# A change to a kernel

A Trainium2 kernel in raw Bass for eight cores. Each change is traced through the code before it is run; then its result is given, and at the end why.

## The inputs

From the reference program:

~~~python
D_MODEL = 2048
BATCH = 4
SEQ = 2048
DEPTH = 1
DEC_BATCH = 128
DEC_SEQ = 4
PAST_LEN = 16384
MIX_WIDTH = D_MODEL
C_CONV = MIX_WIDTH // 2
C_POOL = MIX_WIDTH - C_CONV
CONV_HEADS = 8
CONV_HEAD_DIM = C_CONV // CONV_HEADS
CONV_WIDTH = 31
POOL_WINDOWS = (2, 4, 8, 16)
N_POOL_GROUPS = len(POOL_WINDOWS)
POOL_GROUP = C_POOL // N_POOL_GROUPS
MAX_WINDOW = max(POOL_WINDOWS)
D_FF = 4 * D_MODEL
N_META = 16
EPS = 1e-6
def setup_inputs(seed: int = 0) -> dict:
    key = jax.random.key(seed)
    ks = jax.random.split(key, 20)
    f32 = jnp.float32
    n = lambda k, s, sc: jax.random.normal(k, s, f32) * sc
    return {
        "x_prompt": n(ks[0], (BATCH, SEQ, D_MODEL), 1.0),
        "x_sample": n(ks[1], (DEC_BATCH, DEC_SEQ, D_MODEL), 1.0),
        "state_conv": n(ks[2], (DEPTH, DEC_BATCH, CONV_WIDTH - 1, C_CONV), 0.5),
        "state_pool": n(ks[3], (DEPTH, DEC_BATCH, MAX_WINDOW - 1, C_POOL), 1.0),
        "meta_tokens": n(ks[4], (N_META, D_MODEL), 1.0),
        "norm_mix_g": 1.0 + n(ks[5], (DEPTH, D_MODEL), 0.02),
        "w_in": n(ks[6], (DEPTH, D_MODEL, 2 * C_CONV + C_POOL), D_MODEL ** -0.5),
        "w_dw": n(ks[7], (DEPTH, CONV_WIDTH, C_CONV), CONV_WIDTH ** -0.5),
        "b_dw": n(ks[8], (DEPTH, C_CONV), 0.02),
        "conv_ln_g": 1.0 + n(ks[9], (DEPTH, C_CONV), 0.02),
        "conv_ln_b": n(ks[10], (DEPTH, C_CONV), 0.02),
        "w_pool": n(ks[11], (DEPTH, N_POOL_GROUPS, POOL_GROUP, POOL_GROUP), POOL_GROUP ** -0.5),
        "pool_scale": 1.0 + n(ks[12], (DEPTH, C_POOL), 0.1),
        "w_out": n(ks[13], (DEPTH, C_CONV + C_POOL, D_MODEL), (C_CONV + C_POOL) ** -0.5),
        "norm_ffn_g": 1.0 + n(ks[14], (DEPTH, D_MODEL), 0.02),
        "w_up": n(ks[15], (DEPTH, D_MODEL, D_FF), D_MODEL ** -0.5),
        "w_down": n(ks[16], (DEPTH, D_FF, D_MODEL), D_FF ** -0.5),
        "final_norm_g": 1.0 + n(ks[17], (D_MODEL,), 0.02),
    }
~~~

## The kernel

This version passes the check below. Parts that the changes do not touch are left out, as marked.

~~~python
import contextlib
import numpy as np
import concourse.bass as bass
import concourse.mybir as mybir
from concourse.bass_utils import run_bass_kernel_spmd
F32 = mybir.dt.float32
BF16 = mybir.dt.bfloat16
AF = mybir.ActivationFunctionType
ALU = mybir.AluOpType
D = 2048
NPR = 1024
NH = 30
NS = 64
NSEQ = 16
PC = NH + NPR
NCOL = PC + NS
NTOK = NPR + NS
CC = 1024
DFF = 8192
EPS = 1e-6
WINDOWS = (2, 4, 8, 16)
UW = 1608
RW = 1600
XW = PC + NSEQ * 19
NR = 9
ARENA_BYTES = 212800
def bc(ap, dims):
    return bass.AP(ap.tensor, ap.offset, [list(ap.ap[0])] + [list(d) for d in dims])
TB = [(0, 512), (512, 512), (1024, 94)]
TBK = [(0, 512), (512, 512), (1024, 64)]
FIRST = [("g", 0), ("a", 0), ("g", 1), ("a", 1), ("g", 2)]
MAIN = [("x", 7), ("x", 6), ("cv", 0), ("g", 3), ("ln", 0), ("a", 3), ("cv", 1), ("x", 5), ("ln", 1), ("g", 4),
        ("cv", 2), ("a", 4), ("ln", 2), ("pm", 3), ("x", 4), ("cv", 3), ("g", 5), ("ln", 3), ("a", 5), ("cv", 4), ("pm", 2), ("g", 6),
        ("ln", 4), ("a", 6), ("cv", 5), ("x", 3), ("ln", 5), ("g", 7), ("cv", 6), ("a", 7), ("ln", 6), ("x", 2), ("x", 1),
        ("cv", 7), ("x", 0), ("pm", 1), ("ln", 7), ("pm", 0)]
CHUNKS = FIRST + [("a", 2)] + [it for it in MAIN if it[0] in "gax"]
MIXED = [("a", 2, 0), ("g", 0, 2), ("a", 2, 1), ("a", 0, 2), ("g", 1, 2), ("a", 1, 2), ("g", 2, 2), ("a", 2, 2)]
ROW = {"a": 0, "g": CC, "x": 2 * CC}
GATE_ORDER = [(j, tb) for tb in range(3) for j in range(3)] + [(j, tb) for j in range(3, 8) for tb in range(3)]
def build():
    nc = bass.Bass("TRN2", target_bir_lowering=False)
    dr = lambda n, s, k="ExternalInput": nc.dram_tensor(n, s, F32, kind=k).ap()
    xs0_d = dr("xs0", [8, 128, 1024])
    xs1_d = dr("xs1", [8, 128, 1024])
    xs2_d = dr("xs2", [128, 16 * 94])
    xr_d = dr("xr", [4, 128, 4 * NTOK])
    win_d = dr("w_in", [24, 128, D])
    wout_d = dr("w_out", [16, 128, D])
    wup_d = dr("w_up", [64, 128, D])
    wdn_d = dr("w_down", [64, 128, D])
    wpool_d = dr("w_pool", [128, 4 * 2 * 256])
    gv_d = dr("gv", [128, 48])
    prm_d = dr("prm", [128, 32])
    tap_d = dr("tap", [128, 8 * 4 * 8])
    i32_d = dr("i32", [128, 32])
    uch_d = dr("uch", [8, 128, NSEQ * 34])
    xph_d = dr("xph", [8, 128, NSEQ * 19])
    sc_d = dr("sc", [NSEQ, 30, CC])
    sp_d = dr("sp", [NSEQ, 15, CC])
    y_d = dr("y", [128, 16, NTOK], "ExternalOutput")
    uo_d = dr("uo", [128, 8 * 94], "ExternalOutput")
    xo_d = dr("xo", [128, 8 * 94], "ExternalOutput")
    nch_d = dr("nch", [NSEQ, 26, CC], "ExternalOutput")
    nph_d = dr("nph", [NSEQ, 11, CC], "ExternalOutput")
    with contextlib.ExitStack() as st:
        arena = st.enter_context(nc.sbuf_tensor("arena", [128, ARENA_BYTES // 4], F32))
        psum = st.enter_context(nc.psum_tensor("psum", [128, 8, 512], F32))
        sem = lambda n: st.enter_context(nc.semaphore(n))
        def view(off, dtype, nelem):
            nb = nelem * (4 if dtype == F32 else 2)
            assert off % 4 == 0 and nb % 4 == 0 and off + nb <= ARENA_BYTES, (off, nb)
            v = arena[:, off // 4:(off + nb) // 4]
            return v if dtype == F32 else v.bitcast(dtype)
        cur = [0]
        def alloc(nbytes):
            o = cur[0]
            cur[0] += (nbytes + 31) // 32 * 32
            return o
# ... lines 79 to 82 left out
        o_xfp = alloc(8 * 94 * 4)
        o_ring = alloc(NR * 4096)
        o_ht = alloc(16 * NCOL * 2)
        o_hc = alloc(16 * NTOK * 2)
        o_p = alloc(32768 + 3 * UW * 2)
        o_z = alloc(8 * NTOK * 4 + 3 * 2048 + NTOK * 4)
        assert cur[0] <= ARENA_BYTES, cur[0]
        o_u = o_p + 32768
        o_c32 = o_z + 4 * RW * 2 + 64
        o_v = o_c32 + 2 * NTOK * 4
        o_cb = o_v + NTOK * 4
        o_wt = o_cb + 2 * NTOK * 2
        o_sig = o_wt + 2 * 2048
        assert o_sig + 2 * NCOL * 4 <= o_z + 8 * NTOK * 4 + 3 * 2048 + NTOK * 4
        onesf = view(o_onesf, F32, 128)
        onesb = view(o_onesb, BF16, 128)
        GV = view(o_gv, F32, 48).rearrange("p (k c) -> p k c", k=3)
        PRM = view(o_prm, F32, 32).rearrange("p (j k) -> p j k", j=8)
        TAP = view(o_tap, F32, 256).rearrange("p (j k) -> p j k", j=8)
        I32 = view(o_i32, F32, 32)
        EPSC = view(o_eps, F32, 1)
        WP = view(o_wp, BF16, 2048).rearrange("p (g k d) -> p g k d", g=4, k=2)
        RSB = view(o_rs, F32, NCOL)
        UFP = view(o_ufp, F32, 752).rearrange("p (j t) -> p j t", j=8)
        XFP = view(o_xfp, F32, 752).rearrange("p (j t) -> p j t", j=8)
        RING = [view(o_ring + s * 4096, BF16, D) for s in range(NR)]
        W16 = [r.rearrange("p (c e) -> p c e", c=16) for r in RING]
        W8 = [r.rearrange("p (c e) -> p c e", c=8) for r in RING]
        HT = view(o_ht, BF16, 16 * NCOL).rearrange("p (c t) -> p c t", c=16)
        H2T = view(o_ht, BF16, 16 * NTOK).rearrange("p (c t) -> p c t", c=16)
        HC = view(o_hc, BF16, 16 * NTOK).rearrange("p (c t) -> p c t", c=16)
        AT = view(o_hc, BF16, 8 * NTOK).rearrange("p (c t) -> p c t", c=8)
# ... lines 115 to 117 left out
        SQA = [view(o_z + 6016 + s * 2048, F32, 512) for s in range(4)]
        SQ2 = view(o_z + 6016 + 8192, F32, 16 * 94)
        ACCA = view(o_z + 6016 + 8192 + 6016, F32, NCOL)
        XB = [view(o_p + s * XW * 4, F32, XW) for s in range(2)]
        SAB = [view(o_p + (2 + s) * XW * 4, F32, XW) for s in range(2)]
        PD = [view(o_p + 4 * XW * 4 + s * XW * 2, BF16, XW) for s in range(4)]
        U = [view(o_u + s * UW * 2, BF16, UW) for s in range(3)]
        R = [view(o_z + q * RW * 2, BF16, RW) for q in range(4)]
        C32 = [view(o_c32 + s * NTOK * 4, F32, NTOK) for s in range(2)]
        V = view(o_v, F32, NTOK)
        CB = view(o_cb, BF16, NTOK)
        CSQ = view(o_cb + NTOK * 2, BF16, NTOK)
        WT = [view(o_wt + s * 2048, BF16, 1024).rearrange("p (q k m) -> p q k m", q=4, k=8) for s in range(2)]
        SIG = [view(o_sig + s * NCOL * 4, F32, NCOL) for s in range(2)]
        X1 = [view(o_p + d * NTOK * 4, F32, NTOK) for d in range(8)] + [view(o_z + d * NTOK * 4, F32, NTOK) for d in range(8)]
        X1Q = [view(o_p, F32, 4 * NTOK), view(o_p + 16 * NTOK, F32, 4 * NTOK), view(o_z, F32, 4 * NTOK), view(o_z + 16 * NTOK, F32, 4 * NTOK)]
        RR = [view(o_z + 8 * NTOK * 4 + s * 2048, F32, 512) for s in range(3)]
        ACC = view(o_z + 8 * NTOK * 4 + 3 * 2048, F32, NTOK)
        def bank(b, n=512):
            return psum[:, b, 0:n]
        units, RANK = {}, {}
        reader_of, count = [], {"act": 0, "dve": 0}
        def unit(name, engine):
            units[name] = len(reader_of)
            count[engine] += 1
            reader_of.append((engine, count[engine]))
            RANK[name] = count[engine]
        for kind, j in FIRST[:2]:
            unit((kind, j, 0), "dve")
        unit(("ss", 0, 0), "act")
        for kind, j in FIRST[2:]:
            unit((kind, j, 0), "dve")
        for kind, j in FIRST:
# ... lines 151 to 155 left out
        for kind, j in MAIN:
            for tb in range(3):
                if kind in "gax":
                    unit((kind, j, tb), "dve")
                if kind == "cv":
                    unit((kind, j, tb), "act")
                if kind == "ln":
                    unit(("mu", j, tb), "dve")
                    unit(("e2", j, tb), "dve")
                if kind == "pm":
                    for oc in range(2):
                        unit((kind, j, oc, tb), "act")
        WO_ORDER = [(d, tb) for d in range(14) for tb in range(3)] + [(d, tb) for tb in range(3) for d in (14, 15)]
        DN_LAST = [(d, tb) for tb in range(3) for d in range(16)]
        SS_AFTER = {(1, 1): 0, (7, 2): 1, (15, 2): 2}
        for d, tb in WO_ORDER:
            unit(("wo", d, tb), "dve")
        for g in range(8):
            for f in range(8):
                for tb in range(3):
                    if g == 0 and f == 0:
                        unit(("ss", 1, tb), "act")
                    unit(("up", g, f, tb), "dve")
            if g < 7:
                for d in range(16):
                    for tb in range(3):
                        unit(("dn", g, d, tb), "dve")
            else:
                for d, tb in DN_LAST:
                    unit(("dn", g, d, tb), "dve")
                    if (d, tb) in SS_AFTER:
                        unit(("ss", 2, SS_AFTER[(d, tb)]), "act")
        def done(name):
            return units[name] + 1
        LAST = [done((kind, j, 2)) for kind, j in CHUNKS]
        LAST += [done(("wo", d, 2)) for d in range(16)]
        for g in range(8):
            LAST += [done(("up", g, f, 2)) for f in range(8)]
            LAST += [done(("dn", g, 2 * i + 1, 2)) for i in range(8)]
        BLK_WO, BLK_UP = 24, 40
        GI = {jt: n + 1 for n, jt in enumerate(GATE_ORDER)}
        RSI = {}
        for k in range(3):
            for tb in range(3):
                RSI[(k, tb)] = 3 * k + tb + 1
        s_unit = sem("unit_done")
        s_read = {"act": sem("act_read_bank"), "dve": sem("dve_read_bank")}
        s_w = [sem("w_in%d" % i) for i in range(NR)]
        s_x0 = [sem("x0_in%d" % i) for i in range(8)]
        s_x1 = [sem("x1_in%d" % i) for i in range(8)]
        s_x2 = sem("x2_in")
        s_gv, s_par, s_wp = sem("gv_in"), sem("par_in"), sem("wp_in")
        s_hist = [sem("hist_in%d" % i) for i in range(3)]
        s_xh = [sem("xhist_in%d" % i) for i in range(2)]
        s_xr = [sem("xr_in%d" % i) for i in range(4)]
        s_r = sem("r_in")
        s_const = sem("const_ready")
        s_sq, s_acc = sem("square"), sem("sum_step")
        s_hta, s_htd = sem("ht_act"), sem("ht_dve")
        s_ln0, s_rs = sem("ln_of_ss"), sem("rs_ready")
        s_sig, s_sgr = sem("sigmoid"), sem("sig_rs")
        s_u, s_xb, s_pstep, s_pool = sem("u_done"), sem("xb_done"), sem("pool_step"), sem("pool_done")
        s_wt, s_cb, s_m2 = sem("wt_ready"), sem("cb_ready"), sem("mu_sq")
        s_lv, s_rstd, s_z, s_sg, s_ct = sem("ln_v"), sem("rstd"), sem("z_ready"), sem("silu_gate"), sem("ct_ready")
        s_h2, s_at = sem("h2_ready"), sem("at_done")
        s_y, s_out, s_copy = sem("y_ready"), sem("y_out"), sem("hist_out")
        def sync_program():
            eng = nc.sync
            eng.dma_start(out=GV, in_=gv_d.rearrange("p (k c) -> p k c", k=3)).then_inc(s_gv, 16)
            for i in range(8):
                eng.dma_start(out=XS0[:, 2 * i:2 * i + 2, :], in_=xs0_d[i].rearrange("p (c t) -> p c t", c=2)).then_inc(s_x0[i], 16)
            eng.wait_ge(s_w[3], 16)
            eng.dma_start(out=XS2, in_=xs2_d.rearrange("p (c t) -> p c t", c=16)).then_inc(s_x2, 16)
            for i in range(8):
                eng.dma_start(out=XS1[:, 2 * i:2 * i + 2, :], in_=xs1_d[i].rearrange("p (c t) -> p c t", c=2)).then_inc(s_x1[i], 16)
            eng.dma_start(out=PRM, in_=prm_d.rearrange("p (j k) -> p j k", j=8)).then_inc(s_par, 16)
            eng.dma_start(out=TAP, in_=tap_d.rearrange("p (j k) -> p j k", j=8)).then_inc(s_par, 16)
            eng.dma_start(out=I32, in_=i32_d).then_inc(s_par, 16)
            def load_xhist(k):
                if k == 0:
                    eng.wait_ge(s_acc, 34)
                    eng.wait_ge(s_hta, 16)
                if k >= 2:
                    eng.wait_ge(s_pool, k - 1)
                eng.dma_start(out=XB[k % 2][:, PC:XW], in_=xph_d[7 - k]).then_inc(s_xh[k % 2], 16)
            def load_r(j):
                eng.wait_ge(s_read["dve"], max(RANK[("a", j, tb)] for tb in range(3)))
                eng.wait_ge(s_u, j + 1)
                if j >= 1:
                    eng.wait_ge(s_unit, done(("cv", j - 1, 2)))
                for q in range(4):
                    eng.dma_start(out=R[q], in_=bc(U[j % 3][32 * q:32 * q + 32, :], [[2, 4], [1, RW]])).then_inc(s_r, 16)
            load_xhist(0)
            load_xhist(1)
            load_r(0)
            for kind, j in MAIN:
                if kind == "cv" and j < 7:
                    load_r(j + 1)
                if kind == "x" and 7 - j + 1 >= 2 and j > 0:
                    load_xhist(7 - j + 1)
            eng.wait_ge(s_pool, 8)
            eng.dma_start(out=X1Q[0], in_=xr_d[0]).then_inc(s_xr[0], 16)
            eng.wait_ge(s_unit, done(("pm", 0, 1, 2)))
            eng.wait_ge(s_r, 64 * 8)
            eng.dma_start(out=X1Q[1], in_=xr_d[1]).then_inc(s_xr[1], 16)
            eng.wait_ge(s_ct, 8)
            eng.dma_start(out=X1Q[2], in_=xr_d[2]).then_inc(s_xr[2], 16)
            eng.dma_start(out=X1Q[3], in_=xr_d[3]).then_inc(s_xr[3], 16)
            eng.wait_ge(s_unit, done(("wo", 15, 2)))
            eng.dma_start(out=uo_d, in_=UFP.rearrange("p j t -> p (j t)")).then_inc(s_out, 16)
            eng.dma_start(out=xo_d, in_=XFP.rearrange("p j t -> p (j t)")).then_inc(s_out, 16)
            eng.dma_start(out=nch_d, in_=sc_d[:, 4:30, :]).then_inc(s_copy, 16)
            eng.dma_start(out=nph_d, in_=sp_d[:, 4:15, :]).then_inc(s_copy, 16)
            n_out = 2
            for tb, (c0, n) in enumerate(TBK):
                for d in range(0, 16, 2):
                    eng.wait_ge(s_y, 16 * tb + d + 2)
                    src = X1Q[d // 4].rearrange("p (d t) -> p d t", d=4)[:, d % 4:d % 4 + 2, c0:c0 + n]
                    eng.dma_start(out=y_d[:, d:d + 2, c0:c0 + n], in_=src).then_inc(s_out, 16)
                    n_out += 1
            eng.wait_ge(s_out, 16 * n_out)
            eng.wait_ge(s_copy, 32)
        def gpsimd_program():
            eng = nc.gpsimd
            def load_w(b):
                if b < BLK_WO:
                    kind, j = CHUNKS[b]
                    src = win_d[b]
                elif b < BLK_UP:
                    src = wout_d[b - BLK_WO]
                else:
                    g, i = divmod(b - BLK_UP, 16)
                    src = wup_d[8 * g + i] if i < 8 else wdn_d[8 * g + i - 8]
                if b >= NR:
                    eng.wait_ge(s_unit, LAST[b - NR])
                eng.dma_start(out=RING[b % NR], in_=src).then_inc(s_w[b % NR], 16)
            def load_hist(j):
                if j >= 3:
                    eng.wait_ge(s_r, 64 * (j - 2))
                eng.dma_start(out=U[j % 3][:, PC:PC + NSEQ * 34], in_=uch_d[j]).then_inc(s_hist[j % 3], 16)
            def sig_times_rs(j, tb):
                c0, n = TB[tb]
                eng.wait_ge(s_sig, GI[(j, tb)])
                eng.tensor_tensor(out=SIG[j % 2][:, c0:c0 + n], in0=SIG[j % 2][:, c0:c0 + n], in1=RSB[:, c0:c0 + n], op=ALU.mult
                                  ).then_inc(s_sgr, 1)
# ... lines 301 to 324 left out
            for n in range(6):
                load_w(NR + n)
            n = 6
            for kind, j in MAIN:
# ... lines 329 to 331 left out
                if kind in "gax":
                    load_w(NR + n)
                    n += 1
                if kind == "cv" and j + 3 < 8:
                    load_hist(j + 3)
            for b in range(NR + n, 168):
                load_w(b)
        def tensor_program():
            eng = nc.tensor
            def begin(name):
                n = units[name]
                if n >= 8:
                    engine, rank = reader_of[n - 8]
                    eng.wait_ge(s_read[engine], rank)
                return n % 8
            def weights(b):
                eng.wait_ge(s_w[b % NR], 16 * (b // NR + 1))
                return b % NR
            def proj(name, slot, tb):
                c0, n = TB[tb]
                b = begin(name)
                for c in range(16):
                    ins = eng.matmul(bank(b, n), W16[slot][:, c, :], HT[:, c, c0:c0 + n], start=(c == 0), stop=(c == 15))
                ins.then_inc(s_unit, 1)
            def sum_squares(k, tb, src, steps):
                c0, n = (TBK if k else TB)[tb]
                b = begin(("ss", k, tb))
                eng.wait_ge(s_acc, steps)
                eng.matmul(bank(b, n), onesf, src[:, c0:c0 + n], start=True, stop=True).then_inc(s_unit, 1)
            eng.wait_ge(s_const, 6)
            slot = weights(0)
            b = begin((FIRST[0][0], FIRST[0][1], 0))
            for c in range(16):
                if c % 2 == 0:
                    eng.wait_ge(s_hta, c // 2 + 1)
                else:
                    eng.wait_ge(s_htd, c // 2 + 1)
                ins = eng.matmul(bank(b), W16[slot][:, c, :], HT[:, c, 0:512], start=(c == 0), stop=(c == 15))
            ins.then_inc(s_unit, 1)
            for n in range(1, 5):
                kind, j = FIRST[n]
                proj((kind, j, 0), weights(n), 0)
                if n == 1:
                    sum_squares(0, 0, ACCA, 15)
            for c in range(16):
                if c % 2 == 0:
                    eng.wait_ge(s_hta, 8 + c // 2 + 1)
                else:
                    eng.wait_ge(s_htd, 9 + c // 2 + 1)
                for n in range(5):
                    kind, j = FIRST[n]
                    b = begin((kind, j, 1)) if c == 0 else units[(kind, j, 1)] % 8
                    ins = eng.matmul(bank(b), W16[n][:, c, :], HT[:, c, 512:1024], start=(c == 0), stop=(c == 15))
                    if c == 15:
                        ins.then_inc(s_unit, 1)
            sum_squares(0, 1, ACCA, 34)
            sum_squares(0, 2, ACCA, 34)
            slot = weights(5)
            for name in MIXED:
                proj(name, CHUNKS.index(name[:2]), name[2])
            def conv(j):
                eng.wait_ge(s_wt, j + 1)
                eng.wait_ge(s_r, 64 * (j + 1))
                for tb, (c0, n) in enumerate(TBK):
                    b = begin(("cv", j, tb))
                    for k in range(8):
                        o = c0 + 8 * (k // 2) + k % 2
                        for q in range(4):
                            dst = psum[32 * q:32 * q + 32, b, 0:n]
                            if tb < 2:
                                rhs = R[q][:, o:o + n]
                            else:
                                dst = dst.rearrange("p (s t) -> p s t", s=NSEQ)
                                rhs = bc(R[q][:, PC - 1024 + o:], [[34, NSEQ], [1, 4]])
                            ins = eng.matmul(dst, WT[j % 2][:, q, k, :], rhs, start=(k == 0), stop=(k == 7))
                    ins.then_inc(s_unit, 1)
            def layer_norm(j):
                eng.wait_ge(s_cb, 6 * j + 6)
                for tb, (c0, n) in enumerate(TBK):
                    b = begin(("mu", j, tb))
                    eng.matmul(bank(b, n), onesb, CB[:, c0:c0 + n], start=True, stop=True).then_inc(s_unit, 1)
                    b = begin(("e2", j, tb))
                    eng.matmul(bank(b, n), onesb, CSQ[:, c0:c0 + n], start=True, stop=True).then_inc(s_unit, 1)
            def pool_mm(gi):
                eng.wait_ge(s_wp, 16)
                eng.wait_ge(s_pool, 8 - 2 * gi)
                for tb, (c0, n) in enumerate(TBK):
                    for oc in range(2):
                        b = begin(("pm", gi, oc, tb))
                        for kc in range(2):
                            src = PD[(7 - 2 * gi - kc) % 4]
                            if tb < 2:
                                out, rhs = bank(b, n), src[:, NH + c0:NH + c0 + n]
                            else:
                                out = bank(b, n).rearrange("p (s t) -> p s t", s=NSEQ)
                                rhs = bc(src[:, PC + 15:], [[19, NSEQ], [1, 4]])
                            ins = eng.matmul(out, WP[:, gi, kc, oc * 128:(oc + 1) * 128], rhs, start=(kc == 0), stop=(kc == 1))
                        ins.then_inc(s_unit, 1)
            n = 6
            for kind, j in MAIN:
                if kind in "gax":
                    slot = weights(n)
                    n += 1
                    for tb in range(3):
                        proj((kind, j, tb), slot, tb)
                if kind == "cv":
                    conv(j)
                if kind == "ln":
                    layer_norm(j)
                if kind == "pm":
                    pool_mm(j)
            def out_part(d, tb, slot, chunks, first, last):
                c0, n = TBK[tb]
                b = begin(("wo", d, tb)) if first else units[("wo", d, tb)] % 8
                for c in chunks:
                    ins = eng.matmul(bank(b, n), W16[slot][:, c, :], HC[:, c, c0:c0 + n], start=(first and c == chunks[0]),
                                     stop=(last and c == chunks[-1]))
                if last:
                    ins.then_inc(s_unit, 1)
            eng.wait_ge(s_ct, 7)
            eng.wait_ge(s_read["act"], RANK[("pm", 1, 1, 2)])
            most = [0, 1, 2, 3, 4, 5, 6] + list(range(10, 16))
            for d in range(2):
                slot = weights(BLK_WO + d)
                for tb in range(3):
                    out_part(d, tb, slot, most, True, False)
            eng.wait_ge(s_ct, 8)
            eng.wait_ge(s_read["act"], RANK[("pm", 0, 1, 2)])
            for d in range(2):
                for tb in range(3):
                    out_part(d, tb, (BLK_WO + d) % NR, [7, 8, 9], False, True)
            for d, tb in WO_ORDER[6:]:
                out_part(d, tb, weights(BLK_WO + d) if tb == 0 else (BLK_WO + d) % NR, list(range(16)), True, True)
            for g in range(8):
                for f in range(8):
                    slot = weights(BLK_UP + 16 * g + f)
                    for tb, (c0, n) in enumerate(TBK):
                        if g == 0 and f == 0:
                            sum_squares(1, tb, ACC, ACC_STEP[(1, 15, tb)])
                            eng.wait_ge(s_h2, WO_ORDER.index((15, tb)) + 1)
                        b = begin(("up", g, f, tb))
                        for c in range(16):
                            ins = eng.matmul(bank(b, n), W16[slot][:, c, :], H2T[:, c, c0:c0 + n], start=(c == 0), stop=(c == 15))
                        ins.then_inc(s_unit, 1)
                def down(d, tb):
                    c0, n = TBK[tb]
                    slot = weights(BLK_UP + 16 * g + 8 + d // 2)
                    if d == 0:
                        eng.wait_ge(s_at, 24 * g + 21 + tb + 1)
                    b = begin(("dn", g, d, tb))
                    for f in range(8):
                        lhs = W8[slot][:, f, 128 * (d % 2):128 * (d % 2) + 128]
                        ins = eng.matmul(bank(b, n), lhs, AT[:, f, c0:c0 + n], start=(f == 0), stop=(f == 7))
                    ins.then_inc(s_unit, 1)
                if g < 7:
                    for d in range(16):
                        for tb in range(3):
                            down(d, tb)
                else:
                    for d, tb in DN_LAST:
                        down(d, tb)
# ... lines 493 to 495 left out
        ACC_STEP, SQ_STEP = {}, {}
# ... lines 497 to 504 left out
        def scalar_program():
            eng = nc.scalar
            def got(name):
                eng.wait_ge(s_unit, done(name))
                return units[name] % 8
            def rsqrt_row(k, tb):
                c0, n = (TBK if k else TB)[tb]
                i = RSI[(k, tb)]
                b = got(("ss", k, tb))
                eng.activation(out=RSB[:, c0:c0 + n], in_=bank(b, n), func=AF.Ln, scale=1.0 / D, bias=EPSC).then_inc(s_read["act"], 1)
                eng.wait_ge(s_read["act"], RANK[("ss", k, tb)])
                eng.activation(out=RSB[:, c0:c0 + n], in_=RSB[:, c0:c0 + n], func=AF.Exp, scale=-0.5).then_inc(s_rs, 1)
            def prepare(tb, src, s_in, base):
                for c in range(16):
# ... lines 519 to 522 left out
                    if c == 0:
                        dst = ACCA[:, 512 * tb:512 * tb + 512]
                    else:
                        dst = SQA[c % 4]
                        if c >= 5:
                            eng.wait_ge(s_acc, (0 if tb == 0 else 19) + c - 4)
                        elif tb == 1:
                            eng.wait_ge(s_acc, 15)
                    eng.activation(out=dst, in_=src[:, c, :], func=AF.Square).then_inc(s_sq, 1)
            def sigmoid(j, tb):
                c0, n = TB[tb]
                eng.wait_ge(s_read["dve"], RANK[("g", j, tb)])
                eng.activation(out=SIG[j % 2][:, c0:c0 + n], in_=SIG[j % 2][:, c0:c0 + n], func=AF.Sigmoid).then_inc(s_sig, 1)
            tables = lambda name: eng.preload_act_table_set(name)
            LOGEXP, SIGM = "natural_log_exp_and_others", "sigmoid_and_others"
# ... lines 538 to 557 left out
            def conv_out(j):
                bias = PRM[:, j, 0:1]
                if j >= 2:
                    eng.wait_ge(s_ct, j - 1)
                if j >= 1:
                    eng.wait_ge(s_unit, done(("e2", j - 1, 2)))
                for tb, (c0, n) in enumerate(TBK):
                    b = got(("cv", j, tb))
                    eng.activation(out=CB[:, c0:c0 + n], in_=bank(b, n), func=AF.Identity, bias=bias).then_inc(s_cb, 1)
                    eng.activation(out=CSQ[:, c0:c0 + n], in_=bank(b, n), func=AF.Square, bias=bias).then_inc(s_cb, 1)
                    eng.activation(out=C32[j % 2][:, c0:c0 + n], in_=bank(b, n), func=AF.Identity, bias=bias
                                   ).then_inc(s_read["act"], 1)
            def norm_stats(j):
                if j >= 1:
                    eng.wait_ge(s_ct, j)
                for tb, (c0, n) in enumerate(TBK):
                    b = got(("mu", j, tb))
                    eng.activation(out=V[:, c0:c0 + n], in_=bank(b, n), func=AF.Square).then_inc(s_m2, 1)
                tables(LOGEXP)
                eng.wait_ge(s_read["dve"], RANK[("e2", j, 2)])
                eng.activation(out=V, in_=V, func=AF.Ln, bias=EPSC).then_inc(s_lv, 1)
                eng.wait_ge(s_lv, j + 1)
                eng.activation(out=V, in_=V, func=AF.Exp, scale=-0.5).then_inc(s_rstd, 1)
                tables(SIGM)
            def silu_gate(j):
                eng.wait_ge(s_z, j + 1)
                eng.activation(out=V, in_=C32[j % 2], func=AF.Sigmoid, bias=PRM[:, j, 2:3]).then_inc(s_sg, 1)
            due = None
            for kind, j in MAIN:
                if kind == "g":
                    sigmoid(j, 0)
                    sigmoid(j, 1)
                if kind in "gax" and due is not None:
                    silu_gate(due)
                    due = None
                if kind == "g":
                    sigmoid(j, 2)
                if kind == "cv":
                    conv_out(j)
                if kind == "ln":
                    norm_stats(j)
                    due = j
                if kind == "pm":
                    for tb, (c0, n) in enumerate(TBK):
                        for oc in range(2):
                            b = got(("pm", j, oc, tb))
                            jo = 2 * j + oc
                            eng.activation(out=HC[:, 8 + jo, c0:c0 + n], in_=bank(b, n), func=AF.Identity, scale=PRM[:, jo, 3:4]
                                           ).then_inc(s_read["act"], 1)
            silu_gate(7)
            tables(LOGEXP)
            def square(k, d, tb):
                c0, n = TBK[tb]
                i = SQ_STEP[(k, d, tb)]
                if d == 0:
                    dst = ACC[:, c0:c0 + n]
                else:
                    dst = RR[i % 3][:, 0:n]
                    if SQ_STEP[(k, d, tb)] > 36:
                        eng.wait_ge(s_acc, ACC_BEFORE[i - 3])
                eng.activation(out=dst, in_=X1[d][:, c0:c0 + n], func=AF.Square).then_inc(s_sq, 1)
            ACC_BEFORE = {i: ACC_STEP[key] for key, i in SQ_STEP.items()}
            for d, tb in WO_ORDER:
                c0, n = TBK[tb]
                eng.wait_ge(s_read["dve"], RANK[("wo", d, tb)])
                eng.activation(out=H2T[:, d, c0:c0 + n], in_=X1[d][:, c0:c0 + n], func=AF.Identity, scale=GV[:, 1, d:d + 1]
                               ).then_inc(s_h2, 1)
                square(1, d, tb)
            for g in range(8):
                for f in range(8):
                    for tb, (c0, n) in enumerate(TBK):
                        k = 24 * g + 3 * f + tb
                        if g == 0 and f == 0:
                            rsqrt_row(1, tb)
                        eng.wait_ge(s_read["dve"], RANK[("up", g, f, tb)])
# ... lines 633 to 639 left out
        def vector_program():
            eng = nc.vector
            def got(name):
                eng.wait_ge(s_unit, done(name))
                return units[name] % 8
            acc_n = [0]
            def add_square(dst, src, i):
                eng.wait_ge(s_sq, i)
                if acc_n[0]:
                    eng.wait_ge(s_acc, acc_n[0])
                eng.tensor_tensor(out=dst, in0=dst, in1=src, op=ALU.add).then_inc(s_acc, 1)
                acc_n[0] += 1
            def prepare(tb, src, s_in, base):
                for c in range(16):
                    if tb == 1 and c == 8:
                        gate(2, 0)
                    if c % 2 == 1:
                        eng.wait_ge(s_in[c // 2], 16)
                        eng.tensor_scalar(out=HT[:, c, 512 * tb:512 * tb + 512], in0=src[:, c, :], scalar1=GV[:, 0, c:c + 1],
                                          scalar2=None, op0=ALU.mult).then_inc(s_htd, 1)
                    if c >= 1:
                        add_square(ACCA[:, 512 * tb:512 * tb + 512], SQA[c % 4], base + c + 1)
            def prepare_last():
                eng.wait_ge(s_x2, 16)
                eng.tensor_tensor(out=HT[:, :, 1024:NCOL], in0=XS2, in1=bc(GV[:, 0, :], [[1, 16], [0, 94]]), op=ALU.mult
                                  ).then_inc(s_htd, 1)
                for h in (8, 4, 2, 1):
                    eng.wait_ge(s_sq, 17)
                    eng.wait_ge(s_acc, acc_n[0])
                    dst = SQ2[:, 0:94 * h] if h > 1 else ACCA[:, 1024:NCOL]
                    eng.tensor_tensor(out=dst, in0=SQ2[:, 0:94 * h], in1=SQ2[:, 94 * h:188 * h], op=ALU.add).then_inc(s_acc, 1)
                    acc_n[0] += 1
            def gate(j, tb):
                c0, n = TB[tb]
                b = got(("g", j, tb))
                eng.wait_ge(s_rs, RSI[(0, tb)])
                if j >= 2:
                    eng.wait_ge(s_read["dve"], RANK[("a", j - 2, tb)])
                eng.tensor_tensor(out=SIG[j % 2][:, c0:c0 + n], in0=bank(b, n), in1=RSB[:, c0:c0 + n], op=ALU.mult
                                  ).then_inc(s_read["dve"], 1)
            def glu(j, tb):
# ... lines 681 to 714 left out
            def pooling(j):
# ... lines 716 to 731 left out
                if k >= 4:
                    eng.wait_ge(s_unit, done(("pm", (11 - k) // 2, 1, 2)))
                eng.scalar_tensor_tensor(out=PD[k % 4][:, NH:XW], in0=src[:, NH:XW], scalar=1.0 / w, in1=X[:, NH:XW],
                                         op0=ALU.mult, op1=ALU.subtract).then_inc(s_pool, 1)
            def taps(j):
                if j >= 2:
                    eng.wait_ge(s_unit, done(("cv", j - 2, 2)))
                eng.tensor_tensor(out=WT[j % 2].rearrange("p q k m -> p (q k) m"), in0=bc(I32, [[0, 32], [1, 32]]),
                                  in1=bc(TAP[:, j, :], [[1, 32], [0, 32]]), op=ALU.mult).then_inc(s_wt, 1)
            def centre(j):
                for tb, (c0, n) in enumerate(TBK):
                    be = got(("e2", j, tb))
                    bm = units[("mu", j, tb)] % 8
                    eng.wait_ge(s_m2, 3 * j + tb + 1)
                    eng.wait_ge(s_read["act"], RANK[("cv", j, tb)])
                    eng.tensor_tensor(out=C32[j % 2][:, c0:c0 + n], in0=C32[j % 2][:, c0:c0 + n], in1=bank(bm, n), op=ALU.subtract
                                      ).then_inc(s_read["dve"], 1)
                    eng.tensor_tensor(out=V[:, c0:c0 + n], in0=bank(be, n), in1=V[:, c0:c0 + n], op=ALU.subtract
                                      ).then_inc(s_read["dve"], 1)
            def normalise(j):
                eng.wait_ge(s_rstd, j + 1)
                eng.wait_ge(s_read["dve"], RANK[("e2", j, 2)])
                eng.scalar_tensor_tensor(out=C32[j % 2], in0=C32[j % 2], scalar=PRM[:, j, 1:2], in1=V, op0=ALU.mult, op1=ALU.mult
                                         ).then_inc(s_z, 1)
            def silu(j):
                eng.wait_ge(s_sg, j + 1)
                eng.scalar_tensor_tensor(out=HC[:, j, :], in0=C32[j % 2], scalar=PRM[:, j, 2:3], in1=V, op0=ALU.add, op1=ALU.mult
                                         ).then_inc(s_ct, 1)
            eng.wait_ge(s_gv, 16)
# ... lines 761 to 770 left out
            for kind, j, tb in MIXED:
                if kind == "g":
                    gate(j, tb)
                else:
                    glu(j, tb)
            eng.wait_ge(s_par, 48)
            taps(0)
            taps(1)
            due = None
            for kind, j in MAIN:
                if kind in "gax":
                    step = {"g": gate, "a": glu, "x": pool_in}[kind]
                    step(j, 0)
                    if due is not None:
                        normalise(due)
                    step(j, 1)
                    step(j, 2)
                    if due is not None:
                        silu(due)
                        due = None
                    if kind == "x":
                        pooling(j)
                if kind == "ln":
                    centre(j)
                    due = j
                    if j + 2 < 8:
                        taps(j + 2)
            normalise(7)
            silu(7)
            def mix_add(name, d, tb):
                c0, n = TBK[tb]
                b = got(name)
                eng.tensor_tensor(out=X1[d][:, c0:c0 + n], in0=bank(b, n), in1=X1[d][:, c0:c0 + n], op=ALU.add
                                  ).then_inc(s_read["dve"], 1)
            def take_square(k, d, tb):
                c0, n = TBK[tb]
                if d > 0:
                    i = SQ_STEP[(k, d, tb)]
                    add_square(ACC[:, c0:c0 + n], RR[i % 3][:, 0:n], i)
            for n, (d, tb) in enumerate(WO_ORDER):
                eng.wait_ge(s_xr[d // 4], 16)
                mix_add(("wo", d, tb), d, tb)
                if n >= 1:
                    take_square(1, *WO_ORDER[n - 1])
            take_square(1, *WO_ORDER[-1])
            for g in range(8):
                for f in range(8):
                    for tb, (c0, n) in enumerate(TBK):
                        k = 24 * g + 3 * f + tb
                        b = got(("up", g, f, tb))
                        if g == 0 and f == 0:
                            eng.wait_ge(s_rs, RSI[(1, tb)])
                            eng.wait_ge(s_acc, acc_n[0])
                        if k >= 3:
                            eng.wait_ge(s_at, k - 2)
                        eng.scalar_tensor_tensor(out=RR[k % 3][:, 0:n], in0=bank(b, n), scalar=0.0, in1=RSB[:, c0:c0 + n],
                                                 op0=ALU.max, op1=ALU.mult).then_inc(s_read["dve"], 1)
                if g < 7:
                    for d in range(16):
                        for tb in range(3):
                            eng.wait_ge(s_read["dve"], RANK[("dn", g - 1, d, tb) if g else ("wo", d, tb)])
                            mix_add(("dn", g, d, tb), d, tb)
            def scale_out(d, tb):
                c0, n = TBK[tb]
                eng.wait_ge(s_rs, RSI[(2, tb)])
                eng.wait_ge(s_read["dve"], RANK[("dn", 7, d, tb)])
                eng.scalar_tensor_tensor(out=X1[d][:, c0:c0 + n], in0=X1[d][:, c0:c0 + n], scalar=GV[:, 2, d:d + 1],
                                         in1=RSB[:, c0:c0 + n], op0=ALU.mult, op1=ALU.mult).then_inc(s_y, 1)
            for n, (d, tb) in enumerate(DN_LAST):
                eng.wait_ge(s_read["dve"], RANK[("dn", 6, d, tb)])
                mix_add(("dn", 7, d, tb), d, tb)
                if n >= 1:
                    take_square(2, *DN_LAST[n - 1])
                if tb == 1 and d >= 4:
                    scale_out(d - 4, 0)
                if tb == 2 and d % 4 == 3:
                    scale_out(12 + d // 4, 0)
            take_square(2, *DN_LAST[-1])
# ... lines 849 to 857 left out
_NC_CACHE = {}
def kernel(x_prompt, x_sample, state_conv, state_pool, meta_tokens, norm_mix_g, w_in, w_dw, b_dw,
# ... lines 860 to 878 left out
    for i in range(8):
        b, h = i // 2, i % 2
        if h == 0:
            halo = np.concatenate([np.zeros((NH - 16, D), np.float32), meta_tokens], axis=0)
        else:
            halo = x_prompt[b, NPR - NH:NPR]
        xin = np.concatenate([halo, x_prompt[b, h * NPR:(h + 1) * NPR], x_sample[16 * i:16 * i + 16].reshape(NS, D)], axis=0)
# ... lines 886 to 926 left out
~~~

## The check

Each version is built for the chip and then run in the instruction-level simulator with its race detector on. The run must end, and the outputs must be finite and agree with the reference within bounds. A version can fail by a data race, a semaphore race, a deadlock, NaN or inf, wrong values, a read of memory that it has not written, or a refusal by the build. The simulator fills memory that was never written with NaN and refuses most reads of bytes that still belong to an earlier tile.

## Change 1, to the kernel above

~~~diff
--- before.py
+++ after.py
@@ -32,7 +32,7 @@
 MAIN = [("x", 7), ("x", 6), ("cv", 0), ("g", 3), ("ln", 0), ("a", 3), ("cv", 1), ("x", 5), ("ln", 1), ("g", 4),
         ("cv", 2), ("a", 4), ("ln", 2), ("pm", 3), ("x", 4), ("cv", 3), ("g", 5), ("ln", 3), ("a", 5), ("cv", 4), ("pm", 2), ("g", 6),
         ("ln", 4), ("a", 6), ("cv", 5), ("x", 3), ("ln", 5), ("g", 7), ("cv", 6), ("a", 7), ("ln", 6), ("x", 2), ("x", 1),
-        ("cv", 7), ("x", 0), ("pm", 1), ("ln", 7), ("pm", 0)]
+        ("cv", 7), ("pm", 1), ("ln", 7), ("x", 0), ("pm", 0)]
 CHUNKS = FIRST + [("a", 2)] + [it for it in MAIN if it[0] in "gax"]
 MIXED = [("a", 2, 0), ("g", 0, 2), ("a", 2, 1), ("a", 0, 2), ("g", 1, 2), ("a", 1, 2), ("g", 2, 2), ("a", 2, 2)]
 ROW = {"a": 0, "g": CC, "x": 2 * CC}
@@ -207,7 +207,7 @@
         s_gv, s_par, s_wp = sem("gv_in"), sem("par_in"), sem("wp_in")
         s_hist = [sem("hist_in%d" % i) for i in range(3)]
         s_xh = [sem("xhist_in%d" % i) for i in range(2)]
-        s_xr = [sem("xr_in%d" % i) for i in range(4)]
+        s_xr = [sem("xr_in%d" % i) for i in range(7)]
         s_r = sem("r_in")
         s_const = sem("const_ready")
         s_sq, s_acc = sem("square"), sem("sum_step")
@@ -254,13 +254,14 @@
                 if kind == "x" and 7 - j + 1 >= 2 and j > 0:
                     load_xhist(7 - j + 1)
             eng.wait_ge(s_pool, 8)
-            eng.dma_start(out=X1Q[0], in_=xr_d[0]).then_inc(s_xr[0], 16)
+            for d in range(4):
+                eng.dma_start(out=X1[d], in_=xr_d[0, :, NTOK * d:NTOK * d + NTOK]).then_inc(s_xr[d], 16)
             eng.wait_ge(s_unit, done(("pm", 0, 1, 2)))
             eng.wait_ge(s_r, 64 * 8)
-            eng.dma_start(out=X1Q[1], in_=xr_d[1]).then_inc(s_xr[1], 16)
+            eng.dma_start(out=X1Q[1], in_=xr_d[1]).then_inc(s_xr[4], 16)
             eng.wait_ge(s_ct, 8)
-            eng.dma_start(out=X1Q[2], in_=xr_d[2]).then_inc(s_xr[2], 16)
-            eng.dma_start(out=X1Q[3], in_=xr_d[3]).then_inc(s_xr[3], 16)
+            eng.dma_start(out=X1Q[2], in_=xr_d[2]).then_inc(s_xr[5], 16)
+            eng.dma_start(out=X1Q[3], in_=xr_d[3]).then_inc(s_xr[6], 16)
             eng.wait_ge(s_unit, done(("wo", 15, 2)))
             eng.dma_start(out=uo_d, in_=UFP.rearrange("p j t -> p (j t)")).then_inc(s_out, 16)
             eng.dma_start(out=xo_d, in_=XFP.rearrange("p j t -> p (j t)")).then_inc(s_out, 16)
@@ -427,6 +428,15 @@
                                 rhs = bc(src[:, PC + 15:], [[19, NSEQ], [1, 4]])
                             ins = eng.matmul(out, WP[:, gi, kc, oc * 128:(oc + 1) * 128], rhs, start=(kc == 0), stop=(kc == 1))
                         ins.then_inc(s_unit, 1)
+            def out_part(d, tb, slot, chunks, first, last):
+                c0, n = TBK[tb]
+                b = begin(("wo", d, tb)) if first else units[("wo", d, tb)] % 8
+                for c in chunks:
+                    ins = eng.matmul(bank(b, n), W16[slot][:, c, :], HC[:, c, c0:c0 + n], start=(first and c == chunks[0]),
+                                     stop=(last and c == chunks[-1]))
+                if last:
+                    ins.then_inc(s_unit, 1)
+            most = [0, 1, 2, 3, 4, 5, 6] + list(range(10, 16))
             n = 6
             for kind, j in MAIN:
                 if kind in "gax":
@@ -438,23 +448,16 @@
                     conv(j)
                 if kind == "ln":
                     layer_norm(j)
-                if kind == "pm":
+                if kind == "pm" and j > 0:
                     pool_mm(j)
-            def out_part(d, tb, slot, chunks, first, last):
-                c0, n = TBK[tb]
-                b = begin(("wo", d, tb)) if first else units[("wo", d, tb)] % 8
-                for c in chunks:
-                    ins = eng.matmul(bank(b, n), W16[slot][:, c, :], HC[:, c, c0:c0 + n], start=(first and c == chunks[0]),
-                                     stop=(last and c == chunks[-1]))
-                if last:
-                    ins.then_inc(s_unit, 1)
             eng.wait_ge(s_ct, 7)
             eng.wait_ge(s_read["act"], RANK[("pm", 1, 1, 2)])
-            most = [0, 1, 2, 3, 4, 5, 6] + list(range(10, 16))
-            for d in range(2):
-                slot = weights(BLK_WO + d)
-                for tb in range(3):
-                    out_part(d, tb, slot, most, True, False)
+            for tb in range(2):
+                out_part(0, tb, weights(BLK_WO), most, True, False)
+            pool_mm(0)
+            out_part(0, 2, BLK_WO % NR, most, True, False)
+            for tb in range(3):
+                out_part(1, tb, weights(BLK_WO + 1), most, True, False)
             eng.wait_ge(s_ct, 8)
             eng.wait_ge(s_read["act"], RANK[("pm", 0, 1, 2)])
             for d in range(2):
@@ -604,7 +607,6 @@
                             jo = 2 * j + oc
                             eng.activation(out=HC[:, 8 + jo, c0:c0 + n], in_=bank(b, n), func=AF.Identity, scale=PRM[:, jo, 3:4]
                                            ).then_inc(s_read["act"], 1)
-            silu_gate(7)
             tables(LOGEXP)
             def square(k, d, tb):
                 c0, n = TBK[tb]
@@ -795,8 +797,6 @@
                     due = j
                     if j + 2 < 8:
                         taps(j + 2)
-            normalise(7)
-            silu(7)
             def mix_add(name, d, tb):
                 c0, n = TBK[tb]
                 b = got(name)
@@ -808,7 +808,7 @@
                     i = SQ_STEP[(k, d, tb)]
                     add_square(ACC[:, c0:c0 + n], RR[i % 3][:, 0:n], i)
             for n, (d, tb) in enumerate(WO_ORDER):
-                eng.wait_ge(s_xr[d // 4], 16)
+                eng.wait_ge(s_xr[d if d < 4 else 3 + d // 4], 16)
                 mix_add(("wo", d, tb), d, tb)
                 if n >= 1:
                     take_square(1, *WO_ORDER[n - 1])
~~~

### Trace

1. Hunks in order.
 - `MAIN`: tail becomes `cv 7, pm 1, ln 7, x 0, pm 0`, which changes unit numbers, banks and read ranks.
 - `s_xr`: 4 semaphores become 7.
 - Sync: `X1Q[0]` is loaded as four DMAs into `X1[0..3]` on `s_xr[0..3]`; quarters 1 to 3 use `s_xr[4..6]`.
 - Tensor: `out_part` and `most` move up; `pool_mm(0)` leaves the loop and is issued after the partial groups wo(0,0) and wo(0,1).
 - Scalar: the trailing `silu_gate(7)` is removed.
 - Vector: the trailing `normalise(7)` and `silu(7)` are removed; the `s_xr` index changes.

2. Unit numbers. Let cv 7 start at v: cv 7 is v..v+2, pm 1 is v+3..v+8, ln 7 is v+9..v+14, x 0 is v+15..v+17. With u = v+18, pm 0 is u..u+5, wo(0,0) is u+6, wo(0,1) u+7, wo(0,2) u+8, and wo(1,0..2) u+9..u+11. The registration loop walks the same `MAIN`, so the numbers follow the new order.

3. Does issuing wo(0,0) before pm 0 break the count in `s_unit`? `out_part(0, tb, weights(BLK_WO), most, True, False)` has `last` false, so `if last: ins.then_inc(s_unit, 1)` is not reached. The increments remain pm 0 six times, then wo(0,0), (0,1), (0,2), (1,0), (1,1), (1,2) from the second `out_part` loop. That equals unit order, so `done(...)` keeps its meaning. The Trainium skill's TensorE page states that MATMULs start and complete in program order.

4. Banks. wo(0,0) calls `begin`: u+6-8 = u-2 is x(0,1), read by the vector engine; wo(0,1) waits for u-1, x(0,2). pm 0 then begins at u..u+5 and waits for u-8..u-3: five ln 7 units and x(0,0). Its banks u..u+5 modulo 8 are disjoint from the two open groups at u+6 and u+7. wo(0,2) takes bank u%8 and waits for the scalar read of the first pm 0 unit, already issued. wo(1,0..2) wait for u+1..u+3. Six open groups occupy six distinct banks (u+6, u+7, u, u+1, u+2, u+3 modulo 8). The next `begin`, wo(2,0) = u+12, waits for u+4 in yet another bank. The skill's PSUM page says a `first_mm` clears bits over the whole bank and quadrants; no second group opens in an unfinished group's bank, so no partial sum is lost.

5. Ranks. `wait_ge(s_read[engine], rank)` needs each reader to read in unit order. Vector: `centre(7)` increments mu, e2 for three tb, then x 0 follows; units give ln 7 before x 0. Scalar: cv 7, pm 1, pm 0, also unit order. mu has two readers, but `centre` waits `s_m2 >= 3*7+tb+1`, so the vector increment covers the scalar read as well. The body of `pool_in` is left out.

6. Are the removed blocks still executed? Vector: at `("ln", 7)` `due = 7`; the next gax item is x 0, which runs `step(0,0)`, `normalise(7)`, two more steps, `silu(7)`, `due = None`, `pooling(0)`. Scalar: `norm_stats(7)` sets `due`, and x 0 calls `silu_gate(7)`. Each happens once, so `s_z`, `s_sg` and `s_ct` reach 8. The waits inside them travel with them. `tables(SIGM)` at the end of `norm_stats` still precedes the sigmoid; pm 0 uses Identity after it, and the skill's ScalarE page calls copy and identity fillers of every set.

7. Can the new order lock? PE: cv 7, then `pool_mm(1)` waits `s_pool >= 6`, meaning pooling of x 2 (k=5), whose unit wait is pm 3: earlier. `layer_norm(7)` waits `s_cb >= 48`; `conv_out(7)` needs `s_ct >= 6` and e2(6,2), both earlier. x 0 begins at v+15, waiting v+7, v+8 (pm 1, scalar) and v+9 (mu 7, vector). `centre(7)` needs `s_m2` from `norm_stats(7)`, which needs `s_ct >= 7`; silu(6) ran at x 2. So x 0 proceeds.
 After it, PE waits `s_ct >= 7` and pm 1's rank, both met without later PE work. wo(0,0) and wo(0,1) need only the three x 0 reads. The vector engine between those reads needs `s_rstd` 8, which scalar supplies after e2(7,2) is read. Then `pool_mm(0)` waits `s_pool >= 8`: pooling(0), k=7, waits for pm (11-7)//2 = 2, long done, and silu(7) needs `silu_gate(7)`, which needs `s_z` 8. Nothing there waits for pm 0 or a wo unit. Scalar reaches pm 0 after `silu_gate(7)`. No cycle.

8. Weights. `CHUNKS` filters gax items; x 0 remains last, so block numbers are unchanged (24 blocks). wo d=0 is block 24, slot 6, waiting `s_w[6] >= 48`; load 24 waits `LAST[15]`, a 5. Calling `weights(BLK_WO)` twice repeats the same wait. The next load of slot 6 is block 33, waiting for done wo(0,2), after all pieces of d=0 are done. Block 25 in slot 7 behaves the same way.

9. HC reads. `most` is chunks 0..6 and 10..15. Chunks 0..6 come from silu 0..6 (`s_ct >= 7`); 10..15 are pm 1..3, covered by `RANK[("pm", 1, 1, 2)]`. While PE reads these, the vector engine writes `HC[:, 7]` and scalar writes `HC[:, 8..9]`: different bytes. The remainder `[7, 8, 9]` follows `wait_ge(s_ct, 8)` and pm 0's last rank.

10. The split load. `X1[d]` is at `o_p + d*4352`; four end at 17408, exactly `X1Q[0]`. XB and SAB span 4*1358*4 = 21728 bytes from `o_p`; PD starts at 21728, so pm 0's operand is untouched. The wait `s_pool >= 8` stands before all four DMAs. Source `xr_d[0, :, NTOK*d:NTOK*d+NTOK]` is [128, 1088], matching the destination; the output code's `(d t)` split gives the same layout. Whether left-out `pooling` has readers of XB or SAB on another engine cannot be shown; the start condition is unchanged.

11. Index `d if d < 4 else 3 + d // 4`: d=0..3 gives 0..3, d=4 gives 4, d=8 gives 5, d=12 and 15 give 6. Each semaphore has one DMA of 16 increments and a wait of 16, so no mixed increments.

12. Quarters 1 to 3. `X1Q[1]` (17408..34816) overlaps SAB, PD and the start of U[0]; it waits for pm 0 done, still six counts after u, and `s_r` 512. `X1Q[2..3]` wait `s_ct >= 8`. The vector chain before silu(7) includes e2(7) units (CB and CSQ consumed, cv 7 done, so R and WT too) and all glu calls. `pooling(0)`, now after silu(7), works in XB, SAB and PD, not in the `o_z` range.

13. Sync and GpSimd walks of `MAIN`: x 0 causes no `load_xhist` (`j > 0`), cv 7 no `load_r`, so the sync walk is unchanged. x 0's weight load, block 32, waits for x(0,2), with no GpSimd work in the shown tail after it that anything earlier needs.

14. Weighing. No fault emerged. The riskiest new access is wo(0,0) and wo(0,1) left open in PSUM across `pool_mm(0)`; it is closed by `return n % 8` with eight consecutive units u..u+7 and by the absent `s_unit` increment while `last` is false. Left-out `pool_in` and `pooling` remain the residual doubt. The forecast is a pass.

Verdict before the run: it passes the check (chance of passing: 89 in 100).

### Result

The version passed the check. It also gave the right result on a Trainium2 chip.

## Why change 1 passed

A near version failed with a data race:

~~~text
RaceCondition: Single-core race (core 0)
READ(arena) without proper synchronization with prior op WRITE(arena) which is DVE instruction #256, but this READ is only synchronized with DVE instructions through #254.
[cut]
~~~

From that version to this one:

~~~diff
--- before.py
+++ after.py
@@ -608,5 +608,4 @@
                             eng.activation(out=HC[:, 8 + jo, c0:c0 + n], in_=bank(b, n), func=AF.Identity, scale=PRM[:, jo, 3:4]
                                            ).then_inc(s_read["act"], 1)
-            silu_gate(7)
             tables(LOGEXP)
             def square(k, d, tb):
@@ -799,6 +798,4 @@
                     if j + 2 < 8:
                         taps(j + 2)
-            normalise(7)
-            silu(7)
             def mix_add(name, d, tb):
                 c0, n = TBK[tb]
~~~

The easiest place to break was the tail of convolution block 7. With `("ln", 7), ("x", 0), ("pm", 0)`, `due` is 7 when x 0 arrives, so the loop itself runs `normalise(due)`, `silu(due)` and `silu_gate(due)`. The old copies after the loops had to go, because they would run the same work again.

The near version still had `normalise(7)`, `silu(7)` and `silu_gate(7)` there. Their waits ask for counts already reached in the loop: 8 on `s_rstd`, `s_z` and `s_sg`, and in `normalise(7)` also the rank of `("e2", 7, 2)` on `s_read["dve"]`. The second calls therefore passed at once and held nothing. The second `normalise(7)` rewrites `C32[1]`; the second `silu(7)` and `silu_gate(7)` read it without waiting for that write.

The message fits: a read of `arena` unsynchronised with the write DVE instruction #256, ordered only through #254. The diff between the two versions removes only the three repeated calls, so the race lies in them. The message as printed does not tie #256 to a line of code and does not name the reader. The repeated `silu(7)` reading what the repeated `normalise(7)` has just written fits it, and the repeated `silu_gate(7)` has the same fault. The tensor engine's read of `HC[:, 7]` after `wait_ge(s_ct, 8)` is likewise not ordered after the second `silu(7)`, which rewrites it.

The rule comes from the code: a `wait_ge` on a count already reached orders no later write. The Vector page adds that the drain does not make a same-engine read-after-write safe.

The trace in hindsight. The forecast was right. Step 6 decided it: block 7's normalise, silu and gate run once, in the loop at x 0, so `s_z`, `s_sg` and `s_ct` end at 8. It did not state what a second run would do. Step 13 has false words: "x 0's weight load, block 32". `CHUNKS` has 24 entries, so x 0 is block 23; block 32 is the load issued at that loop trip, a `w_out` block, and it does wait for x(0,2). The bank, slot, rank and byte numbers recount correctly. The pass settles, for the simulator, the doubt left in steps 5, 10 and 14 over the unprinted `pool_in` and `pooling`; the chip run gave the right result.

To carry over. When a reordered schedule makes a loop flush pending work that a trailing call used to flush, check that the trailing call is gone on every engine. Its absolute-count waits are already met and would order nothing on a second run.
